# A change to a kernel

A Trainium2 kernel in Tile for eight cores. Each change is traced through the code before it is run; then its result is given, and at the end why.

## The inputs

From the reference program:

~~~python
D_MODEL = 1024
BATCH = 1
SEQ = 128
DEPTH = 2
DEC_BATCH = 1
DEC_SEQ = 1024
PAST_LEN = 256
GRID_W = 64
N_MIXERS = 2
N_HYENA = (DEPTH + 1) // 2
N_MLA = DEPTH // 2
EPS = 1e-6
HY_WIDTH = D_MODEL
SHORT_CONV = 3
FILTER_BANDS = 16
FILTER_EMB = 1 + 2 * FILTER_BANDS
FILTER_HIDDEN = 64
FAST_DECAY_PCT = 0.3
SLOW_DECAY_PCT = 1.5
DECAY_TARGET = 1e-2
N_HEADS = 16
Q_LORA = 384
KV_LORA = 256
QK_NOPE = 64
QK_ROPE = 32
V_HEAD = 64
ROPE_THETA = 10000.0
Q_BLOCK = 128
MLA_IN = Q_LORA + KV_LORA + QK_ROPE + N_HEADS * V_HEAD
kernel_name = 'hybrid_hyena_mla_diffusion_step'
_drawn_inputs = setup_float32
def setup_float32(seed: int = 0) -> dict:
    key = jax.random.key(0)
    ks = iter(jax.random.split(key, 40))
    f32 = jnp.float32
    def nrm(shape, s=1.0):
        return jax.random.normal(next(ks), shape, f32) * s
    D = D_MODEL
    return {
        'x_prompt': nrm((BATCH, SEQ, D)),
        'x_sample': nrm((DEC_BATCH, DEC_SEQ, D)),
        'cache_ckv': nrm((DEC_BATCH, N_MLA, PAST_LEN, KV_LORA)),
        'cache_kpe': nrm((DEC_BATCH, N_MLA, PAST_LEN, QK_ROPE)),
        'c': nrm((DEC_BATCH, D)),
        'c_ctx': nrm((D,)),
        'norm_w': 1.0 + nrm((DEPTH, D), 0.02),
        'ada_w': nrm((DEPTH, D, 3 * D), 0.5 * D ** -0.5),
        'ada_b': nrm((DEPTH, 3 * D), 0.02),
        'hy_w_in': nrm((N_HYENA, D, 4 * HY_WIDTH), D ** -0.5),
        'hy_conv_w': nrm((N_HYENA, SHORT_CONV, 3 * HY_WIDTH), 0.5),
        'hy_conv_b': nrm((N_HYENA, 3 * HY_WIDTH), 0.02),
        'hy_f_w1': nrm((N_HYENA, FILTER_EMB, FILTER_HIDDEN), FILTER_EMB ** -0.5),
        'hy_f_b1': nrm((N_HYENA, FILTER_HIDDEN), 0.02),
        'hy_f_freq': 1.0 + nrm((N_HYENA, FILTER_HIDDEN), 0.1),
        'hy_f_w2': nrm((N_HYENA, FILTER_HIDDEN, FILTER_HIDDEN), FILTER_HIDDEN ** -0.5),
        'hy_f_b2': nrm((N_HYENA, FILTER_HIDDEN), 0.02),
        'hy_f_w3': nrm((N_HYENA, FILTER_HIDDEN, 2 * HY_WIDTH), FILTER_HIDDEN ** -0.5),
        'hy_f_bias': nrm((N_HYENA, HY_WIDTH), 0.1),
        'hy_w_out': nrm((N_HYENA, HY_WIDTH, D), HY_WIDTH ** -0.5),
        'mla_w_in': nrm((N_MLA, D, MLA_IN), D ** -0.5),
        'mla_q_norm': 1.0 + nrm((N_MLA, Q_LORA), 0.02),
        'mla_w_qb': nrm((N_MLA, Q_LORA, N_HEADS * (QK_NOPE + QK_ROPE)), Q_LORA ** -0.5),
        'mla_kv_norm': 1.0 + nrm((N_MLA, KV_LORA), 0.02),
        'mla_w_kvb': nrm((N_MLA, KV_LORA, N_HEADS * (QK_NOPE + V_HEAD)), KV_LORA ** -0.5),
        'mla_w_o': nrm((N_MLA, N_HEADS * V_HEAD, D), (N_HEADS * V_HEAD) ** -0.5),
        'final_norm': 1.0 + nrm((D,), 0.02),
    }
def setup_float32(seed=0):
    import zlib
    import numpy as np
    out = dict(_drawn_inputs(seed))
    spreads = {}
    factors = {'cache_ckv': 8.0,
     'cache_kpe': 8.0,
     'norm_w': 2.977,
     'hy_conv_b': 8.0,
     'hy_f_b1': 8.0,
     'hy_f_freq': 8.0,
     'hy_f_b2': 8.0,
     'hy_f_bias': 3.347,
     'mla_q_norm': 8.0,
     'mla_kv_norm': 7.321,
     'final_norm': 7.588}
    for name, (base, spread) in spreads.items():
        noise = np.random.default_rng([zlib.crc32(name.encode()), seed]).standard_normal(out[name].shape)
        drawn = base * np.exp(spread * noise) if base else spread * noise
        out[name] = __import__('jax').numpy.asarray(drawn.astype(out[name].dtype))
    for name, factor in factors.items():
        out[name] = (out[name] * factor).astype(out[name].dtype)
    return out
def setup_inputs():
    return {k: jnp.asarray(v).astype(jnp.bfloat16) for k, v in setup_float32(0).items()}
~~~

## The kernel

This version passes the check below. Parts that the changes do not touch are left out, as marked.

~~~python
import math
import ml_dtypes
import numpy as np
import concourse.bass as bass
from concourse import mybir
from concourse.kernels.custom_comms.operand import get_peer_info
from concourse.libnrt import PhysicalAddress, logical_to_physical_core_id
from concourse.kernels.custom_comms.mesh import tile_mesh_allgather_device, tile_mesh_alltoall_device
AF = mybir.ActivationFunctionType
ALU = mybir.AluOpType
AX = mybir.AxisListType
BF = mybir.dt.bfloat16
H = mybir.dt.float16
F32 = mybir.dt.float32
G8 = [list(range(8))]
# ... lines 16 to 27 left out
def _consts():
# ... lines 29 to 47 left out
    P = np.stack(
        [
            np.cos(angp(k)) / 16.0,
            np.sin(angp(ks)) / 16.0,
            (np.cos(angp(k)) * wp).T,
            (np.sin(angp(ks)) * wp).T,
# ... lines 54 to 60 left out
    ex = np.zeros((128, 128))
    ex[:, 0] = (-1.0) ** t
    ex[0, :] = (-1.0) ** k
    P = np.concatenate([P, ex[None]])
# ... lines 65 to 67 left out
    def feats(L):
        f32 = np.float32
        tt = np.linspace(0.0, 1.0, L, dtype=f32)[:, None]
        w = (f32(2.0 * math.pi / L) * np.arange(L, dtype=f32))[:, None]
        bands = np.linspace(1e-4, 15, 16, dtype=f32)[None, :]
        z = np.concatenate([tt, np.cos(bands * w), -np.sin(bands * w)], axis=-1).astype(np.float32)
        return z.T
    z = np.concatenate([feats(1024), feats(128)], axis=1)
    z0 = z.astype(bf16)
    z1 = (z - z0.astype(np.float32)).astype(bf16)
    z2 = (z - z0.astype(np.float32) - z1.astype(np.float32)).astype(bf16)
    c["ZF"] = np.concatenate([z0, z1, z2], axis=0)
    mx = math.log(1e-2) / 0.3
    mn = math.log(1e-2) / 1.5
    d = np.abs(np.linspace(mn, mx, 1024, dtype=np.float32)).reshape(8, 128)
    tt = np.concatenate([np.linspace(0.0, 1.0, 1024, dtype=np.float32), np.linspace(0.0, 1.0, 128, dtype=np.float32)])
    c["DC"] = np.exp(-tt[None, None, :] * d[:, :, None]).astype(np.float16)
    inv = (10000.0 ** (-np.arange(0, 16, 2, dtype=np.float32) / 16.0)).astype(np.float32)
    tok = np.arange(1024)
    ar = (tok // 64)[:, None] * inv
# ... lines 88 to 96 stand in the diff
        own[r, :, :, 16:80] = cs[:, :, r * 64 : r * 64 + 64].transpose(1, 0, 2)
        own[r, :, :, 80:144] = cs[:, :, 512 + r * 64 : 576 + r * 64].transpose(1, 0, 2)
    c["CO"] = own
    return c
def kernel(tc, ins, outs):
    nc = tc.nc
    V, S, T, P = nc.vector, nc.scalar, nc.tensor, nc.gpsimd
    C = {k: nc.inline_tensor(v, name="cst" + k) for k, v in _consts().items()}
    pid = nc.partition_id()
# ... lines 106 to 109 left out
    with tc.sbuf_pool(name="main", bufs=1) as sb:
        def tl(shape, dt, name):
            return sb.tile(shape, dt, name=name)
        s1cm = tc.sbuf_pool(name="ph1", bufs=1)
# ... lines 114 to 119 left out
        IH = tl([128, 128], H, "IH")
# ... lines 121 to 132 left out
        wkv = tl([128, 2, 256], BF, "wkv")
# ... lines 134 to 138 left out
        def late_loads():
            for t_ in range(2):
                nc.sync.dma_start(
                    out=coT[64 + 32 * t_ : 96 + 32 * t_], in_=C["CO"][bass.ds(pid, 1), :, t_, :].rearrange("a p t -> (a p) t")
                )
            nc.sync.dma_start(out=wqb[:], in_=ins["mla_w_qb"][0].rearrange("(k p) n -> p k n", p=128))
            nc.sync.dma_start(out=wkv[:], in_=ins["mla_w_kvb"][0].rearrange("(k p) n -> p k n", p=128))
            nc.sync.dma_start(out=cck[:], in_=ins["cache_ckv"][0, 0].rearrange("(a p) d -> p a d", p=128))
            nc.sync.dma_start(out=ckp[:], in_=ins["cache_kpe"][0, 0].rearrange("(a p) d -> p a d", p=128))
        def tab(nm):
            t_ = s1.tile([128, 4, 4, 512], H, name=nm, tag="tab", bufs=2)
            nc.sync.dma_start(out=t_[:], in_=C[nm][:])
            return t_
# ... lines 152 to 174 left out
        ident = IH[:]
# ... lines 176 to 194 left out
        with tc.psum_pool(name="ps1", bufs=8) as ps:
            def pb(shape, dt, name):
                return ps.tile(shape, dt, name=name, tag="b")
            pv = pb([128, 38], BF, "pv")
            T.transpose(pv[:], small[:], identb[0:38, 0:38])
            V.tensor_copy(out=IH[:], in_=identb)
            V.tensor_copy(out=vecs[:, 0:38], in_=pv[:])
            sc = tl([128, 8, 2], H, "sc")
            S.activation(
                sc[:].rearrange("p k c -> p c k"), vecs[:, 0:16].rearrange("p (c k) -> p c k", c=2), AF.Silu
            )
            def ada_mine(l):
                pa = pb([128, 3, 2], F32, "pa")
                for b in range(3):
                    for k in range(8):
                        T.matmul(
                            pa[:, b, :], lhsT=adaw[l][:, k, b * 128 : (b + 1) * 128], rhs=sc[:, k, :],
# ... lines 212 to 215 left out
                V.tensor_tensor(out=am[:], in0=pa[:], in1=ab.unsqueeze(2).to_broadcast([128, 3, 2]), op=ALU.add)
# ... lines 217 to 222 left out
            def ada_mods(l):
                agv = ag[l][:].rearrange("p r (b c) -> p r b c", b=3)
                for cnd in range(2):
# ... lines 226 to 228 left out
                    V.scalar_tensor_tensor(
                        out=A[:, l, cnd, :], in0=mods[:, l, cnd, 8:16], scalar=1.0,
                        in1=vecs[:, rows["nw"] + 8 * l : rows["nw"] + 8 * l + 8], op0=ALU.add, op1=ALU.mult,
# ... lines 232 to 247 left out
            def sq(i):
                src, n_ = own[i]
                jk = s1.tile([128, 1024], BF, name="jk", bufs=1)
                S.activation(
                    jk[0:n_, 0:512], src[:, 0:512], AF.Square, scale=1.0 / 32, accum_out=ss[0:n_, 2 * i : 2 * i + 1]
# ... lines 253 to 257 left out
                P.tensor_scalar(
                    rr[0:n_, i : i + 1], ss[0:n_, 2 * i : 2 * i + 1], ss[0:n_, 2 * i + 1 : 2 * i + 2], EPS,
                    op0=ALU.add, op1=ALU.add,
                )
                P.tensor_tensor(out=rr[0:n_, i : i + 1], in0=rr[0:n_, i : i + 1], in1=mhalf[0:n_], op=ALU.pow)
            def nt(i):
                src, n_ = own[i]
                xh = s1.tile([80, 1024], H, name="xh", tag="xh", bufs=2)
                V.tensor_scalar(xh[0:n_], src[:], rr[0:n_, i : i + 1], None, op0=ALU.mult)
                px = pb([128, 8, 80], H, "px")
                for k in range(8):
                    T.transpose(px[:, k, 0:n_], xh[0:n_, k * 128 : (k + 1) * 128], ident[0:n_, 0:n_])
# ... lines 270 to 276 left out
            def warm(n_):
                p = pb([128, 512], F32, "pf")
                for _ in range(n_):
                    T.matmul(p[:], lhsT=win[:, 0, 2, :], rhs=win[:, 0:4, 2, :], start=True, stop=True)
# ... lines 281 to 335 left out
            n0 = cc.remote_dma_broadcast_einops(f3(hg[0]), f2(hm[0]), remote_sem=cc.sems[1], repeat=pat)
# ... lines 337 to 414 left out
            cc.wait_inc(cc.sems[1], n0, acquire=[f3(hg[0])])
# ... lines 416 to 439 left out
            La(0, 5), La(1, 5), La(2, 5), pev(2, 0), mkwins(slice(1, 2)), Lv(0), Lv(1), Lv(2), L2s(0), L2s(1), L2s(2)
# ... lines 441 to 444 left out
            pv2 = pb([128, 17], BF, "pv")
# ... lines 446 to 451 left out
            for i in range(6):
                V.tensor_scalar(dg[:, i, :], ident, nrm[:, i : i + 1], None, op0=ALU.mult)
# ... lines 454 to 457 left out
            for a in range(2):
                V.tensor_tensor(
                    out=uv[:, a, :], in0=z[:, 0:512], in1=z[:, 1023:511:-1], op=(ALU.add, ALU.subtract)[a]
# ... lines 461 to 463 left out
            TI = [s1.tile([128, 2, 4, 512], H, name="TI%d" % i, tag="hg%d" % w) for i, w in enumerate((80, 64))]
# ... lines 465 to 469 left out
            for i in range(4):
                p = pb([128, 4, 128], F32, "pf")
                for j in range(4):
                    cs_ = slice(j * 128, (j + 1) * 128)
# ... lines 474 to 479 left out
                S.copy(out=ffT[:, i], in_=p[:])
# ... lines 481 to 491 left out
            S.copy(out=e512[0:1], in_=pe[:])
# ... lines 493 to 495 left out
            def spectrum(gs):
                for g, src, par, ri, edge in gs:
                    p = pb([128, 4, 128], F32, "pf")
                    for i in range(4):
                        for kt in range(4):
                            T.matmul(
                                p[:, i, :], lhsT=TH[:, g, kt, i * 128 : (i + 1) * 128], rhs=ffT[:, src, kt, :],
                                start=(kt == 0), stop=(kt == 3 and edge is None),
                            )
                        if edge is not None:
                            T.matmul(p[:, i, :], lhsT=PT[:, 8, :], rhs=e512[:, edge, :], start=False, stop=True)
                    S.copy(out=HH[:, par, ri], in_=p[:])
# ... lines 508 to 510 left out
            for kt in range(4):
                T.matmul(p[:], lhsT=altc, rhs=ffT[:, 0, kt, :], start=(kt == 0), stop=False)
# ... lines 513 to 516 left out
            for i in range(2):
                p = pb([128, 4, 128], H, "pf")
                for j in range(4):
                    T.transpose(p[:, j, :], uv[:, i, j * 128 : (j + 1) * 128], ident)
# ... lines 521 to 523 left out
            T.transpose(p[:], z[:, 1026:1154], ident)
# ... lines 525 to 529 left out
            S.copy(out=Hp[:, 0:2, :], in_=p[:])
# ... lines 531 to 536 left out
            m1 = s1.tile([128, 2, 512], H, name="m1", tag="xh", bufs=2)
            m2 = s1.tile([128, 2, 512], H, name="m2", tag="xh", bufs=2)
            def forward(g, src, par, ri):
                p = pb([128, 4, 128], F32, "pf")
                for i in range(4):
                    for kt in range(4):
                        T.matmul(
                            p[:, i, :], lhsT=TF[:, g, kt, i * 128 : (i + 1) * 128], rhs=uvT[:, src, kt, :],
                            start=(kt == 0), stop=(kt == 3),
                        )
                S.copy(out=ZZ[:, par, ri, :], in_=p[:].rearrange("p i c -> p (i c)"))
            def product(par):
# ... lines 549 to 555 left out
                V.tensor_tensor(out=yv[:, 1, :], in0=m1[:, 1, :], in1=m2[:, 0, :], op=ALU.add)
# ... lines 557 to 562 left out
            S.copy(out=Zp[:], in_=pz[:])
# ... lines 564 to 569 left out
            P.tensor_tensor(out=Yp[:, 1, :], in0=Yp[:, 2, :], in1=Yp[:, 3, :], op=ALU.add)
# ... lines 571 to 580 left out
            pP = [pb([128, 256], F32, "pf") for _ in range(2)]
# ... lines 582 to 591 left out
            hv = [slice(256 * a, 256 * a + 256) for a in range(2)]
            for j in range(2):
                inv(pQ, slice(0, 512), ((1, 1), (0, 2)), j)
                if j:
                    S.copy(out=Qs[:], in_=pQ[:])
                for a in range(2):
                    inv(pP[a], hv[a], ((0, 0), (1, 3)), j)
            for a in range(2):
                cs_ = hv[a]
                for h in range(2):
                    t0 = 256 * a if h == 0 else 256 - 256 * a
                    r0 = t0 // 64
                    yo = yy[:, 0, cs_] if h == 0 else yy[:, 1, ::-1][:, cs_]
                    V.tensor_tensor(out=yo, in0=pP[a][:], in1=Qs[:, cs_], op=(ALU.add, ALU.subtract)[h])
                    V.tensor_tensor(
                        out=snd[:, r0 : r0 + 4, 16 + 64 * h : 80 + 64 * h],
# ... lines 608 to 610 left out
            warm(7)
# ... lines 612 to 619 left out
            def mkbig(i, l, c0, cp):
                for cnd, o, w in ((1, 0, 16), (0, 16, 128)):
                    src = A[:, 1, cnd, :] if c0 is None else mods[:, l, cnd, c0 : c0 + 8]
                    cp(
                        out=big[:, i, :, o : o + w], in_=src.unsqueeze(2).to_broadcast([128, 8, w])
                    )
            shq = tl([128, 8, 2], H, "shq")
            V.tensor_copy(out=shq[:].rearrange("p k c -> p c k"), in_=mods[:, 1, :, 0:8])
            mkbig(0, 0, 16, V.tensor_copy), mkbig(1, 1, None, V.tensor_copy), mkbig(3, 1, 16, S.copy)
        s1cm.__exit__(None, None, None)
        latecm = tc.sbuf_pool(name="late", bufs=1)
        late = latecm.__enter__()
# ... lines 632 to 641 stand in the diff
        kvg = tl2([128, 8, 3, 144], H, "kvg")
        qg = tl2([128, 8, 3, 144], H, "qg")
        sg2 = tl2([128, 8, 144], H, "sg2")
        groups = ((0, 80), (80, 64))
        gb = tl2([80, 1024], H, "gb")
        gall = tl2([128, 1024], H, "gall")
        x1t = tl2([80, 1024], H, "x1t")
        K = tl2([128, 2, 1408], H, "K")
        Q = tl2([128, 2, 1152], H, "Q")
# ... lines 651 to 658 stand in the diff
        cc = cccm.__enter__()
        minek = tl2([128, 3, 144], H, "minek")
        P.memset(minek[:, 2, :], 0.0)
# ... lines 662 to 668 stand in the diff
        )
        wqs = tl2([128, 3, 192], H, "wqs")
# ... lines 671 to 687 stand in the diff
        s2 = s2cm.__enter__()
        pvcm = tc.psum_pool(name="psv", bufs=1)
        psv = pvcm.__enter__()
        pscm = tc.psum_pool(name="ps2", bufs=1)
        ps = pscm.__enter__()
        nv = [0]
        def pb(shape, dt, name, tag="s"):
            if tag[0] == "v":
                if tag == "v":
                    nv[0] += 1
                    tag = "va" if nv[0] % 2 else "vb"
                return psv.tile(shape, dt, name=name, tag=tag, bufs=1)
            tag = tag if tag in ("lo", "hi") else "s"
            return ps.tile(shape, dt, name=name, tag=tag, bufs=6 if tag == "s" else 3)
        def relayout(name):
            nonlocal pscm, ps
            pscm.__exit__(None, None, None)
# ... lines 705 to 713 stand in the diff
                T.transpose(p[:, d, a * 128 : (a + 1) * 128], cck[:, a, d * 128 : (d + 1) * 128], identb)
        V.tensor_copy(out=cT[:], in_=p[:])
        p = pb([128, 256], BF, "pt")
        for a in range(2):
# ... lines 718 to 723 stand in the diff
            for k in range(8):
                T.matmul(
                    pbq[:, i, :] if i < 5 else pbq[64:128, i, :], lhsT=lw[i](k) if i < 5 else wrk[:, k, :],
                    rhs=shq[:, k, :], start=(k == 0), stop=(k == 7),
                )
        bq = s2.tile([128, 6, 144], F32, name="bq", tag="tg")
        for r_, sl in ((slice(0, 128), slice(0, 5)), (slice(64, 128), slice(5, 6))):
            for cnd, o, w in ((1, 0, 16), (0, 16, 128)):
                S.copy(
# ... lines 733 to 735 left out
        warm(1)
        xa = s2.tile([128, 8, 144], H, name="xa")
        sq = s2.tile([128, 8, 144], BF, name="sq")
# ... lines 739 to 742 left out
        def grow(dst, o, w, h):
            p = pb([128, 4, 128], F32, "po", "s")
            for j in range(4):
                T.matmul(p[0:w, j, :], lhsT=big[:, 3, 4 * h + j, o : o + w], rhs=ident, start=True, stop=True)
            return lambda: S.copy(out=dst[:, h * 512 : (h + 1) * 512], in_=p[0:w].rearrange("p j c -> p (j c)"))
        def xrow():
            p = pb([128, 8, 128], H, "po", "s")
            for k in range(8):
                T.transpose(p[0:80, k, :], x1T[:, k, 0:80], ident)
            return lambda: S.copy(out=x1t[:], in_=p[0:80].rearrange("p k c -> p (k c)"))
        for mp in range(4):
            p = pb([128, 2, 144], F32, "po", "x")
            ms = slice(2 * mp, 2 * mp + 2)
# ... lines 756 to 763 left out
            xg = s2.tile([128, 2, 144], H, name="xg", bufs=2)
            V.tensor_tensor(out=xg[:], in0=p[:], in1=big[:, 0, ms, :], op=ALU.mult)
            V.tensor_tensor(out=x1T[:, ms, :], in0=xg[:], in1=xoT[:, ms, :], op=ALU.add)
# ... lines 767 to 769 left out
            if mp == 1:
                mkbig(2, 1, 0, S.copy)
# ... lines 772 to 785 left out
        def rstd(out, p, n):
            S.activation(out, p, AF.Ln, scale=1.0 / n, bias=epsc[:])
            S.activation(out, out, AF.Exp, scale=-0.5)
        r1 = s2.tile([128, 144], F32, name="r1")
        r1b = s2.tile([128, 144], H, name="r1b")
        rstd(r1[:], pss[:], 1024)
        lat = {}
        def lat_fin(key, p, i0, nt):
            t_ = lat[key] = s2.tile([128, nt, 144], F32, name="l" + key, tag="gg" if key == "kn" else "lqn")
            V.tensor_tensor(out=t_[:], in0=p[:], in1=r1[:].unsqueeze(1).to_broadcast([128, nt, 144]), op=ALU.mult)
            V.tensor_tensor(out=t_[:], in0=t_[:], in1=bq[:, i0 : i0 + nt, :], op=ALU.add)
            sq_ = s2.tile([128, nt, 144], BF, name="sq" + key)
            S.activation(sq_[:], t_[:], AF.Square)
            return sq_
        S.copy(out=r1b[:], in_=r1[:])
        sqq = lat_fin("qn", plq, 0, 3)
        sqk = lat_fin("kn", plk, 3, 2)
        h2h = [s2.tile([128, 4, 144], H, name="h2%d" % hf) for hf in range(2)]
        def h2_(hf, E_):
            ms = slice(4 * hf, 4 * hf + 4)
            E_.tensor_tensor(
                out=h2h[hf][:], in0=xa[:, ms, :], in1=r1b[:].unsqueeze(1).to_broadcast([128, 4, 144]), op=ALU.mult
            )
            E_.tensor_tensor(out=h2h[hf][:], in0=h2h[hf][:], in1=big[:, 2, ms, :], op=ALU.add)
        h2_(0, P)
        def gate(mp, tag="x"):
            p = pb([128, 2, 144], F32, "po", tag)
            for i in range(2):
                m = 2 * mp + i
                mm(p[:, i, :], lambda k: wmg[:, k, m * 128 : (m + 1) * 128])
            return lambda: S.copy(out=gg[:, 2 * mp : 2 * mp + 2, :], in_=p[:])
        def gate_max():
            P.tensor_scalar(tg[:], gg[:], -80.0, None, op0=ALU.max)
        def gate_fin(i):
            hv = slice(4 * (i % 2), 4 * (i % 2) + 4)
            if i < 6:
                kw = dict(bias=1.0) if i // 2 == 1 else dict(scale=-1.0)
                S.activation(tg[:, hv], tg[:, hv], AF.Ln if i // 2 == 1 else AF.Exp, **kw)
            else:
                P.tensor_tensor(out=sg2[:], in0=tg[:], in1=gg[:], op=ALU.mult)
        mineq = s2.tile([128, 3, 144], H, name="mineq")
# ... lines 827 to 829 left out
        if True:
            def lat_r(key, sq_, nt):
# ... lines 832 to 834 left out
                r = s2.tile([128, 144], F32, name="r" + key)
# ... lines 836 to 838 left out
            kr = s2.tile([128, 144], F32, name="kr")
            V.tensor_tensor(out=kr[64:128], in0=plr[64:128], in1=r1[64:128], op=ALU.mult)
            V.tensor_tensor(out=kr[64:128], in0=kr[64:128], in1=bq[64:128, 5, :], op=ALU.add)
            k1 = s2.tile([128, 144], F32, name="k1")
# ... lines 843 to 846 left out
            n1 = cc.remote_dma_broadcast_einops(f3(qg), f2(mineq), remote_sem=cc.sems[1], repeat="R p f -> S p R f")
            V.tensor_copy(out=minek[64:96, 2, :], in_=k1[96:128])
            V.tensor_tensor(out=minek[64:96, 2, :], in0=k1[64:96], in1=minek[64:96, 2, :], op=ALU.add)
# ... lines 850 to 854 left out
            n0 = cc.remote_dma_broadcast_einops(f3(kvg), f2(minek), remote_sem=cc.sems[0], repeat="R p f -> S p R f")
            h2_(1, V)
            gg = s2.tile([128, 8, 144], F32, name="gg", tag="gg")
            tg = s2.tile([128, 8, 144], F32, name="tg", tag="tg")
            grow(gb, 0, 80, 1)(), xrow()()
            warm(7)
            gate(0)()
            cc.wait_inc(cc.sems[1], n1, acquire=[f3(qg)])
            cc.wait_inc(cc.sems[0], n0, acquire=[f3(kvg)])
        cccm.__exit__(None, None, None)
        ya1 = tl2([64, 8, 1024], BF, "ya1")
        for t_ in (wo[0:1, 0, 0:1], fnb[0:1, 0:1]):
            V.tensor_copy(out=t_, in_=minek[0:1, 1, 0:1])
        nc.sync.dma_start(out=wo[:], in_=ins["mla_w_o"][0].rearrange("(k p) n -> p k n", p=128))
        nc.sync.dma_start(out=fnb[:], in_=ins["final_norm"][:].partition_broadcast(128))
        wog = late.tile([128, 8, 1024], H, name="wog", tag="wmg")
        def fold(*ks):
            for k in ks:
                P.tensor_tensor(out=wog[:, k, :], in0=wo[:, k, :], in1=gall[:], op=ALU.mult)
# ... lines 874 to 902 stand in the diff
            E_.tensor_copy(
                out=K[p0 : p0 + 32, h, 0:1024].rearrange("p (r t) -> p r t", r=8), in_=kvg[64:96, :, 2, 16:144]
            )
            if h:
                for g in range(2):
# ... lines 908 to 965 stand in the diff
        def score(i):
            p = sco[i] = ps.tile([128, 1536], F32, name="sc", tag="sc", bufs=2)
            if tiles[i] is None:
                for h in range(2):
                    lo, hi = KQ[h]
                    T.matmul(
                        p[:, 128 * h : 128 * h + 128], lhsT=Q[lo:hi, h, 1024:1152], rhs=K[lo:hi, h, 1280:1408],
                        start=True, stop=True,
                    )
                return
            h, qt = tiles[i]
            lo, hi = KQ[h]
            for k0, kw in KEYS:
                T.matmul(
                    p[:, k0 : k0 + kw], lhsT=Q[lo:hi, h, qt * 128 : (qt + 1) * 128], rhs=K[lo:hi, h, k0 : k0 + kw],
                    start=True, stop=True,
                )
        def soft(i):
            c = col(i)
            e = eS[:, i % 3, :]
            p = sco[i]
            if tiles[i] is None:
                V.tensor_reduce(nm[:, c : c + 2], p[:, 0:256].rearrange("p (n w) -> p n w", n=2), AX.X, ALU.min)
                for j in range(2):
                    cs = slice(128 * j, 128 * j + 128)
                    S.activation(e[:, cs], p[:, cs], AF.Exp, scale=-1.0, bias=nm[:, c + j : c + j + 1])
            else:
                V.tensor_reduce(nm[:, c : c + 1], p[:, 0:1280], AX.X, ALU.min)
                S.activation(e[:], p[:, 0:1280], AF.Exp, scale=-1.0, bias=nm[:, c : c + 1])
            nb = 10 if tiles[i] else 2
            if i < BYDMA:
# ... lines 997 to 1006 stand in the diff
            S.activation(den[n0 : n0 + 64, 0:qw], po[d0 : d0 + 64, c0 : c0 + qw], AF.Ln)
            S.activation(den[n0 : n0 + 64, 0:qw], den[n0 : n0 + 64, 0:qw], AF.Exp, scale=-1.0)
            late_v.append(lambda: norm_v(po, den, c0, h, q0, qw))
        late_v = []
        def norm_v(po, den, c0, h, q0, qw):
            n0 = 0 if h == 0 else 64
            if q0 == 1024:
                dst = o2[0][:, :, 0:16]
# ... lines 1015 to 1019 left out
            V.tensor_tensor(
                out=dst[n0 : n0 + 64], in0=po[n0 : n0 + 64, c0 : c0 + qw].rearrange("p (r t) -> p r t", r=nr),
                in1=den[n0 : n0 + 64, 0:qw].rearrange("p (r t) -> p r t", r=nr), op=ALU.mult,
            )
        def pv(i):
            if tiles[i] is None:
                po = pb([128, 256], F32, "pv", "va")
                for h in range(2):
                    T.matmul(
                        po[:, 128 * h : 128 * h + 128], lhsT=VV[:, 10, 2 * h : 2 * h + 2, :], rhs=eT[:, i % 4, h, :],
                        start=True, stop=True,
                    )
                return lambda: [norm(po, 128 * h, h, 1024, 128) for h in range(2)]
# ... lines 1033 to 1039 stand in the diff
                    po[:, 128 * j : 128 * j + 128], lhsT=VV[:, kt, 2 * h : 2 * h + 2, :], rhs=eT[:, i % 4, kt, :],
                    start=(kt == 0), stop=(kt == 9),
                )
# ... lines 1043 to 1090 stand in the diff
                fin()
                fresh.extend(late_v[n_:])
            return fin
        fresh = []
# ... lines 1095 to 1112 stand in the diff
        r2 = [s3.tile([128, 8, w], H, name="r2%d" % gi) for gi, (o, w) in enumerate(groups)]
        og = [s3.tile([128, 8, w], H, name="og%d" % gi) for gi, (o, w) in enumerate(groups)]
        ya = [wout[0:80], ya1[:]]
        yb = [s3.tile([w, 1024], BF, name="y%d" % gi) for gi, (o, w) in enumerate(groups)]
        jk = s3.tile([80, 1024], BF, name="jk")
        x2 = s3.tile([80, 1024], F32, name="x2")
        sts = [s3.tile([w, 3], F32, name="sts%d" % gi) for gi, (o, w) in enumerate(groups)]
        a2a = "R P S F -> S P R F"
        with tc.collective(
            replica_groups=G8, shared_outs=[r2[0][:], r2[1][:], ya[0], ya[1]], sems=4
        ) as cc:
# ... lines 1124 to 1126 left out
            def to_first(slot, dst, src):
                for arm in tc.SwitchCoreId([E.Pool], n=256):
# ... lines 1129 to 1137 left out
                    if rank == 0:
                        cc.wait_inc(cc.sems[slot], sum(m.bit_count() for m in masks[1:]), acquire=[dst])
                    else:
                        cc.remote_dma(
                            dst[:, rank], src, remote_sem=cc.sems[slot], pid=pas[0].pnc, routing_id=pas[0].rid,
                            dma_engine_mask=masks[rank],
                        )
            def store(*pieces):
                for arm in tc.SwitchCoreId([E.SP], n=256):
                    if arm.logical % 8 == 0:
                        for dst, own, got in pieces:
                            dv = dst.rearrange("(r p) d -> p r d", r=8)
                            nc.sync.dma_start(out=dv[:, 0], in_=own)
                        for dst, own, got in pieces:
                            dv = dst.rearrange("(r p) d -> p r d", r=8)
                            nc.sync.dma_start(out=dv[:, 1:8], in_=got[:, 1:8])
# ... lines 1154 to 1156 left out
            def rms(gi, parts, mid=None):
                w = groups[gi][1]
                t_ = sts[gi]
                for src, c_, a_ in parts:
                    S.activation(jk[0:w, c_], src, AF.Square, scale=1.0 / 32, accum_out=t_[:, a_ : a_ + 1])
                    if mid and a_ < 2:
                        mid(a_)
                V.scalar_tensor_tensor(
                    out=t_[:, 0:1], in0=t_[:, 0:1], scalar=t_[:, 1:2], in1=t_[:, 2:3], op0=ALU.add, op1=ALU.add
# ... lines 1166 to 1168 left out
                S.activation(t_[:, 0:1], t_[:, 0:1], AF.Ln, bias=epsc[0:w])
                S.activation(t_[:, 0:1], t_[:, 0:1], AF.Exp, scale=-0.5)
            w0 = groups[0][1]
            pf0 = s3.tile([80, 1024], H, name="pf0", tag="pf")
            pw = {}
            CH = (slice(0, 512), slice(512, 768), slice(768, 1024))
            def t0_mm(c_):
                p = pb([w0, 512], F32, "pw", "lo")
                pw[c_.start] = p[:, 0 : c_.stop - c_.start]
                for k in range(8):
                    T.matmul(pw[c_.start], lhsT=og[0][:, k, :], rhs=wo[:, k, c_], start=(k == 0), stop=(k == 7))
            def t0_res(c_):
                V.tensor_tensor(out=x2[:, c_], in0=pw[c_.start], in1=gb[:, c_], op=ALU.mult)
                V.tensor_tensor(out=x2[:, c_], in0=x2[:, c_], in1=x1t[:, c_], op=ALU.add)
                P.tensor_tensor(out=pf0[:, c_], in0=x2[:, c_], in1=fnb[0:w0, c_], op=ALU.mult)
            def t0_norm():
                rms(0, [(x2[:, c_], c_, n_) for n_, c_ in enumerate(CH)])
                V.tensor_scalar(yb[0][:], pf0[:], sts[0][:, 0:1], None, op0=ALU.mult)
            flush()
# ... lines 1188 to 1198 stand in the diff
            ogate(0)
# ... lines 1200 to 1205 stand in the diff
            p1 = {c_.start: t_[:, 0 : c_.stop - c_.start] for c_, t_ in zip(CH, p1t)}
            for k in range(8):
                c_ = [c_ for c_ in CH if c_.start <= 128 * k < c_.stop][0]
                o = 128 * k - c_.start
                T.matmul(
                    p1[c_.start][:, o : o + 128], lhsT=x1T[:, k, 80:144], rhs=ident, start=(o == 0), stop=False,
                )
            t0_res(CH[0])
# ... lines 1214 to 1221 left out
            store(
                (outs[1][0][0:512, :], yb[0][16:80, :], ya[0][16:80]), (outs[0][0], yb[0][0:16, :], ya[0][0:16])
            )
            pf1 = s3.tile([64, 1024], H, name="pf1", tag="pf")
# ... lines 1226 to 1228 left out
            rms(1, [(p1[c_.start], c_, n_) for n_, c_ in enumerate(CH)], pf1_)
            V.tensor_scalar(yb[1][:], pf1[:], sts[1][:, 0:1], None, op0=ALU.mult)
            to_first(3, ya[1], yb[1][:])
            store((outs[1][0][512:1024, :], yb[1][:], ya[1]))
# ... lines 1233 to 1237 left out
~~~

## The check

Each version is built for the chip and then run in the instruction-level simulator with its race detector on. The run must end, and the outputs must be finite and agree with the reference within bounds. A version can fail by a data race, a semaphore race, a deadlock, NaN or inf, wrong values, a read of memory that it has not written, or a refusal by the build. The simulator fills memory that was never written with NaN and refuses most reads of bytes that still belong to an earlier tile. Tile gives a tile its slot at its first write; tiles of one tag take their slots in the order in which the code first writes them, while other ready work may be reordered; a deadlock over slots is found when the kernel is built.

## Change 1, to the kernel above

~~~diff
--- before.py
+++ after.py
@@ -88,9 +88,7 @@
     ac = (tok % 64)[:, None] * inv
     a32 = np.concatenate([ar, ar, ac, ac], axis=1).T
     cs = np.stack([np.cos(a32), np.sin(a32)]).astype(np.float32)
-    csr = np.zeros((96, 2, 1024), np.float32)
-    csr[0:32] = csr[64:96] = cs.transpose(1, 0, 2) / -math.sqrt(96.0)
-    c["CS"] = csr
+    c["CS"] = np.concatenate([cs[0], cs[1]] * 2) / np.float32(-math.sqrt(96.0))
     own = np.zeros((8, 32, 2, 144), np.float32)
     own[:, :, 0, 0:16] = 1.0
     for r in range(8):
@@ -632,10 +630,10 @@
         def tl2(shape, dt, name):
             return late.tile(shape, dt, name=name)
         wmg = late.tile([128, 8, 1024], BF, name="wmg", tag="wmg")
-        csT = late.tile([96, 2, 1024], F32, name="csT", tag="csT")
+        csT = late.tile([128, 1024], F32, name="csT", tag="csT")
         wo = tl2([128, 8, 1024], BF, "wo")
         fnb = tl2([128, 1024], BF, "fnb")
-        for t_ in (csT[0:1, 0, 0:1], wmg[0:1, 0, 0:1]):
+        for t_ in (csT[0:1, 0:1], wmg[0:1, 0, 0:1]):
             V.tensor_copy(out=t_, in_=rcv[0:1, 0, 0:1])
         nc.sync.dma_start(out=csT[:], in_=C["CS"][:])
         nc.sync.dma_start(out=wmg[:], in_=ins["mla_w_in"][0][:, 672:1696].rearrange("(k p) n -> p k n", p=128))
@@ -651,8 +649,7 @@
         VV = tl2([128, 11, 4, 64], H, "VV")
         cT = tl2([128, 2, 256], H, "cT")
         wkn = tl2([128, 2, 128], BF, "wkn")
-        wqn = tl2([128, 3, 128], H, "wqn")
-        wqr = tl2([128, 2, 3, 96], H, "wqr")
+        wqh = tl2([128, 2, 3, 128], H, "wqh")
         f2 = lambda t_: t_[:].rearrange("p s t -> p (s t)")
         f3 = lambda t_: t_[:].rearrange("p r s t -> p r (s t)")
         cccm = tc.collective(replica_groups=G8, shared_outs=[f3(kvg), f3(qg)], sems=2)
@@ -662,7 +659,6 @@
         P.memset(VV[:, :, 1:3, :], 1.0)
         P.memset(K[32:64, 1, :], 0.0)
         P.memset(Q[32:64, 1, :], 0.0)
-        P.memset(wqr[:, :, :, 32:64], 0.0)
         P.tensor_copy(
             out=wkn[:].rearrange("p k (h c) -> p k h c", h=2),
             in_=wkv[:].rearrange("p k (h c) -> p k h c", h=2)[:, :, :, 0:64],
@@ -671,17 +667,18 @@
         for k in range(3):
             P.tensor_scalar(wqs[:, k, :], wqb[:, k, :], vec("qn", k), None, op0=ALU.mult)
         wq4 = wqs[:].rearrange("p k (h c) -> p k h c", h=2)
-        P.tensor_copy(out=wqn[:].rearrange("p k (h c) -> p k h c", h=2), in_=wq4[:, :, :, 0:64])
         for h in range(2):
-            c0 = 64 - 64 * h
-            P.tensor_copy(out=wqr[:, 0, :, c0 : c0 + 32], in_=wq4[:, :, h, 64:96])
+            n0, c0 = 64 * h, 64 - 64 * h
+            P.tensor_copy(out=wqh[:, h, :, n0 : n0 + 64], in_=wq4[:, :, h, 0:64])
+            P.tensor_copy(out=wqh[:, h, :, c0 : c0 + 32], in_=wq4[:, :, h, 64:96])
+            c0 += 32
             for g in range(2):
                 P.tensor_scalar(
-                    wqr[:, 1, :, c0 + 16 * g : c0 + 16 * g + 8], wq4[:, :, h, 72 + 16 * g : 80 + 16 * g], -1.0, None,
+                    wqh[:, h, :, c0 + 16 * g : c0 + 16 * g + 8], wq4[:, :, h, 72 + 16 * g : 80 + 16 * g], -1.0, None,
                     op0=ALU.mult,
                 )
                 P.tensor_copy(
-                    out=wqr[:, 1, :, c0 + 16 * g + 8 : c0 + 16 * g + 16], in_=wq4[:, :, h, 64 + 16 * g : 72 + 16 * g]
+                    out=wqh[:, h, :, c0 + 16 * g + 8 : c0 + 16 * g + 16], in_=wq4[:, :, h, 64 + 16 * g : 72 + 16 * g]
                 )
         S.preload_act_table_set("natural_log_exp_and_others")
         s2cm = tc.sbuf_pool(name="ph2", bufs=1)
@@ -705,9 +702,32 @@
             pscm = tc.psum_pool(name=name, bufs=1)
             ps = pscm.__enter__()
         def warm(n_, tag="s"):
-            p = pb([128, 512], F32, "pt", tag)
+            p = pb([128, 512], F32, "pt") if tag == "s" else ps.tile([128, 512], F32, name="pt", tag=tag, bufs=2)
             for _ in range(n_):
                 T.matmul(p[:], lhsT=IH[:], rhs=PT[:, 0:4, :], start=True, stop=True)
+        def ksl(slot, o, w):
+            if o < 1024:
+                return kvg[:, o // 128 : (o + w) // 128, slot, 16:144]
+            if o < 1280:
+                return cT[:, slot, o - 1024 : o - 1024 + w]
+            return kvg[:, :, slot, 0:16]
+        def kexp(parts, tag):
+            p = pb([128, 512], F32, "pt", tag)
+            o0 = parts[0][0]
+            w0 = sum(w for _, w in parts)
+            for o, w in parts:
+                for k in range(2):
+                    T.matmul(
+                        p[:, o - o0 : o - o0 + w], lhsT=wkn[:, k, :], rhs=ksl(k, o, w), start=(k == 0), stop=(k == 1)
+                    )
+            return p, o0, w0
+        def kput(pk, h, eng):
+            p, o0, w0 = pk
+            r = slice(64 * h, 64 * h + 64)
+            if eng is S:
+                S.copy(out=K[r, h, o0 : o0 + w0], in_=p[r, 0:w0])
+            else:
+                V.tensor_copy(out=K[r, h, o0 : o0 + w0], in_=p[r, 0:w0])
         p = pb([128, 2, 256], BF, "pt")
         for a in range(2):
             for d in range(2):
@@ -718,6 +738,16 @@
             T.transpose(p[64:96, a * 128 : (a + 1) * 128], ckp[:, a, :], identb)
         V.tensor_copy(out=K[64:96, 0, 1024:1280], in_=p[64:96, :])
         V.tensor_copy(out=K[0:32, 1, 1024:1280], in_=p[64:96, :])
+        pk = kexp(((1024, 256),), "s")
+        kput(pk, 0, S), kput(pk, 1, V)
+        p = pb([128, 2, 2, 64], F32, "pt")
+        for i in range(2):
+            for k in range(2):
+                T.matmul(
+                    p[:, i], lhsT=cT[:, k, 128 * i : 128 * i + 128],
+                    rhs=wkv[:].rearrange("p k (h c) -> p k h c", h=2)[:, k, :, 64:128], start=(k == 0), stop=(k == 1),
+                )
+        V.tensor_copy(out=VV[:, 8:10, 0:4:3, :], in_=p[:])
         lw = [lambda k, i=i: wmi[:, k, i * 128 : (i + 1) * 128] for i in range(5)]
         pbq = pb([128, 6, 2], F32, "pt")
         for i in range(6):
@@ -874,29 +904,6 @@
         o2 = [tl2([128, 8, w], H, "o2%d" % i) for i, (o, w) in enumerate(groups)]
         s3 = late
         stg = s3.tile([128, 3, 128], H, name="stg")
-        def ksl(slot, o, w):
-            if o < 1024:
-                return kvg[:, o // 128 : (o + w) // 128, slot, 16:144]
-            if o < 1280:
-                return cT[:, slot, o - 1024 : o - 1024 + w]
-            return kvg[:, :, slot, 0:16]
-        def kexp(parts, tag):
-            p = pb([128, 512], F32, "pt", tag)
-            o0 = parts[0][0]
-            w0 = sum(w for _, w in parts)
-            for o, w in parts:
-                for k in range(2):
-                    T.matmul(
-                        p[:, o - o0 : o - o0 + w], lhsT=wkn[:, k, :], rhs=ksl(k, o, w), start=(k == 0), stop=(k == 1)
-                    )
-            return p, o0, w0
-        def kput(pk, h, eng):
-            p, o0, w0 = pk
-            r = slice(64 * h, 64 * h + 64)
-            if eng is S:
-                S.copy(out=K[r, h, o0 : o0 + w0], in_=p[r, 0:w0])
-            else:
-                V.tensor_copy(out=K[r, h, o0 : o0 + w0], in_=p[r, 0:w0])
         def krope(h):
             p0 = 64 - 64 * h
             E_ = P if h else V
@@ -908,58 +915,63 @@
                     p0 = 64 - 64 * g
                     P.tensor_copy(out=K[p0 : p0 + 32, g, 1280:1408], in_=stg[64:96, 2, :])
         scale = 1.0 / math.sqrt(96.0)
-        qt1 = s2.tile([96, 2, 512], H, name="qt1")
+        qt1 = s2.tile([128, 512], H, name="qt1")
+        qt2 = s2.tile([128, 512], H, name="qt2")
         qsl = {0: (16, 64), 512: (80, 64), 1024: (0, 16)}
-        def qexp(o, w, tag):
+        def qmm(out, h, o):
             c0, cw = qsl[o]
+            for k in range(3):
+                T.matmul(out, lhsT=wqh[:, h, k, :], rhs=qg[:, :, k, c0 : c0 + cw], start=(k == 0), stop=(k == 2))
+        def qset(h, o, tag):
             p = pb([128, 512], F32, "pt", tag)
-            for k in range(3):
-                T.matmul(p[:, 0:w], lhsT=wqn[:, k, :], rhs=qg[:, :, k, c0 : c0 + cw], start=(k == 0), stop=(k == 2))
-            S.activation(Q[0:64, 0, o : o + w], p[0:64, 0:w], AF.Copy, scale=-scale)
-            S.activation(Q[64:128, 1, o : o + w], p[64:128, 0:w], AF.Copy, scale=-scale)
-        def qrope(o, w, tag, js=(0, 1)):
-            c0, cw = qsl[o]
-            got = {}
-            for j in js:
-                p = pb([96, 512], F32, "pt", tag)
-                for k in range(3):
-                    T.matmul(
-                        p[:, 0:w], lhsT=wqr[:, j, k, :], rhs=qg[:, :, k, c0 : c0 + cw], start=(k == 0), stop=(k == 2)
-                    )
-                got[j] = p
+            qmm(p[:], h, o)
             def fin():
-                if o == 1024:
-                    for h in range(2):
-                        p0 = 64 - 64 * h
-                        V.tensor_scalar(
-                            Q[p0 : p0 + 32, h, o : o + w], got[0][p0 : p0 + 32, 0:w], -scale, None, op0=ALU.mult
-                        )
-                    return
-                for j, p in got.items():
-                    V.tensor_tensor(out=qt1[:, j, :], in0=p[:], in1=csT[:, j, o : o + w], op=ALU.mult)
-                if js[-1] == 1:
-                    for h in range(2):
-                        p0 = 64 - 64 * h
-                        (P if o or h else V).tensor_tensor(
-                            out=Q[p0 : p0 + 32, h, o : o + w], in0=qt1[p0 : p0 + 32, 0, :],
-                            in1=qt1[p0 : p0 + 32, 1, :], op=ALU.add,
-                        )
+                n0, r0 = 64 * h, 64 - 64 * h
+                t_ = slice(o, o + 512)
+                V.tensor_tensor(out=qt1[r0 : r0 + 64, :], in0=p[r0 : r0 + 64, :], in1=csT[r0 : r0 + 64, t_], op=ALU.mult)
+                S.activation(Q[n0 : n0 + 64, h, t_], p[n0 : n0 + 64, :], AF.Copy, scale=-scale)
+                E_ = P if o or h else V
+                E_.tensor_copy(out=qt2[r0 : r0 + 32, :], in_=qt1[r0 + 32 : r0 + 64, :])
+                E_.tensor_tensor(
+                    out=Q[r0 : r0 + 32, h, t_], in0=qt1[r0 : r0 + 32, :], in1=qt2[r0 : r0 + 32, :], op=ALU.add
+                )
             return fin
         wvv = wkv[:].rearrange("p k (h c) -> p k h c", h=2)
-        def vexp(k0):
-            kts = list(range(k0, min(k0 + 4, 11)))
-            p = pb([128, 4, 2, 64], F32, "pt", "va")
-            for i, kt in enumerate(kts):
-                for k in range(2):
-                    T.matmul(
-                        p[:, i], lhsT=ksl(k, kt * 128, 128) if kt < 10 else stg[:, k, :], rhs=wvv[:, k, :, 64:128], start=(k == 0), stop=(k == 1)
-                    )
-            S.copy(out=VV[:, k0 : k0 + len(kts), 0:4:3, :], in_=p[:, 0 : len(kts)])
+        def vmm(out, kt):
+            for k in range(2):
+                T.matmul(
+                    out, lhsT=ksl(k, kt * 128, 128) if kt < 10 else stg[:, k, :], rhs=wvv[:, k, :, 64:128],
+                    start=(k == 0), stop=(k == 1),
+                )
+        def vexp(k0, tag):
+            p = pb([128, 4, 2, 64], F32, "pt", tag)
+            for i in range(4):
+                vmm(p[:, i], k0 + i)
+            return lambda: S.copy(out=VV[:, k0 : k0 + 4, 0:4:3, :], in_=p[:])
+        def prompt_ops(tag):
+            p = pb([128, 4, 128], F32, "pt", tag)
+            for k in range(2):
+                T.matmul(p[:, 0, :], lhsT=wkn[:, k, :], rhs=stg[:, k, :], start=(k == 0), stop=(k == 1))
+            for h in range(2):
+                qmm(p[:, 1 + h, :], h, 1024)
+            vmm(p[:, 3, :], 10)
+            def fin():
+                for h in range(2):
+                    n0, r0 = 64 * h, 64 - 64 * h
+                    V.tensor_scalar(
+                        Q[r0 : r0 + 32, h, 1024:1152], p[r0 : r0 + 32, 1 + h, :], -scale, None, op0=ALU.mult
+                    )
+                for h in range(2):
+                    n0 = 64 * h
+                    S.copy(out=K[n0 : n0 + 64, h, 1280:1408], in_=p[n0 : n0 + 64, 0, :])
+                    S.activation(Q[n0 : n0 + 64, h, 1024:1152], p[n0 : n0 + 64, 1 + h, :], AF.Copy, scale=-scale)
+                S.copy(out=VV[:, 10, 0:4:3, :], in_=p[:, 3, :].rearrange("p (h c) -> p h c", h=2))
+            return fin
         nm = s3.tile([128, 18], F32, name="nm")
         KQ = [(0, 96), (0, 128)]
         tiles = [(h, 4 * g + j) for g in range(2) for h in range(2) for j in range(4)]
-        tiles.insert(8, None)
-        col = lambda i: i if i < 9 else i + 1
+        tiles.insert(6, None)
+        col = lambda i: i if i < 7 else i + 1
         blkpo = {}
         sco = {}
         KEYS = ((0, 512), (512, 512), (1024, 256))
@@ -997,10 +1009,15 @@
                 nc.sync.dma_start_transpose(out=eT[:, i % 4, 0:nb, :], in_=e[:, 0 : 128 * nb])
         def turn(i):
             for g in range(2):
-                p = tp[i][g]
-                for k in range(5):
-                    T.transpose(p[:, k, :], eS[:, i % 3, (5 * g + k) * 128 : (5 * g + k + 1) * 128], ident)
-                (V.tensor_copy if g else S.copy)(out=eT[:, i % 4, 5 * g : 5 * g + 5, :], in_=p[:])
+                if i == 16 or g == 0:
+                    p = ps.tile([128, 10, 128], H, name="pt", tag="sc", bufs=2)
+                for k in range(5 * g, 5 * g + 5):
+                    T.transpose(p[:, k, :], eS[:, i % 3, k * 128 : k * 128 + 128], ident)
+                gs = slice(5 * g, 5 * g + 5)
+                if i == 16:
+                    (V.tensor_copy if g else S.copy)(out=eT[:, i % 4, gs, :], in_=p[:, gs, :])
+            if i < 16:
+                V.tensor_copy(out=eT[:, i % 4], in_=p[:])
         def norm(po, c0, h, q0, qw):
             n0, d0 = (0, 64) if h == 0 else (64, 0)
             den = s3.tile([128, 512], F32, name="den", tag="den", bufs=2)
@@ -1033,7 +1050,7 @@
             h, qt = tiles[i]
             j = qt % 4
             if j == 0:
-                blkpo[h, qt // 4] = pb([128, 512], F32, "pv", "vb" if h == (qt < 4) else "va")
+                blkpo[h, qt // 4] = pb([128, 512], F32, "pv", "vb" if h else "va")
             po = blkpo[h, qt // 4]
             for kt in range(10):
                 T.matmul(
@@ -1043,48 +1060,44 @@
             if i >= 13:
                 return (lambda: norm(po, 128 * (j - 1), h, 128 * (qt - 1), 256)) if j % 2 else None
             return (lambda: norm(po, 0, h, 512 * (qt // 4), 512)) if j == 3 else None
-        relayout("ps3")
-        qexp(0, 512, "lo")
-        fin_q = qrope(0, 512, "lo")
+        fin_q = qset(0, 0, "s")
         fin_q(), krope(0)
-        pk = [kexp(((0, 512),), "hi"), kexp(((512, 512),), "hi"), kexp(((1024, 256), (1280, 128)), "hi")]
-        kput(pk[0], 0, S), kput(pk[1], 0, S), kput(pk[2], 0, V)
+        warm(2)
+        pk = [kexp(((0, 512),), "va"), kexp(((512, 512),), "vb")]
+        kput(pk[0], 0, S), kput(pk[1], 0, S)
         P.tensor_copy(
             out=stg[:].rearrange("p j (r t) -> p j r t", r=8), in_=kvg[:, :, :, 0:16].rearrange("p r j t -> p j r t")
         )
         krope(1)
-        kput(pk[2], 1, S), kput(pk[0], 1, S), kput(pk[1], 1, S)
+        kput(pk[0], 1, S), kput(pk[1], 1, S)
         relayout("ps4")
         eS = sb.tile([128, 3, 1280], H, name="eS", tag="big")
         eT = sb.tile([128, 4, 10, 128], H, name="eT", tag="wmi")
         LAG, BYDMA = 4, 15
         sides = {
-            0: [lambda: vexp(0)],
-            1: [lambda: vexp(4)],
-            2: [lambda: vexp(8)],
-            3: [lambda: qexp(512, 512, "vb"), lambda: gate_max()],
-            4: [lambda: qrope(512, 512, "vb", (0,))],
-            5: [lambda: qrope(512, 512, "vb", (1,)), lambda: gate_fin(0)],
-            6: [lambda: qexp(1024, 128, "vb"), lambda: gate_fin(1)],
-            7: [lambda: qrope(1024, 128, "vb", (0,)), lambda: gate_fin(2)],
+            0: [lambda: qset(1, 0, "va"), lambda: vexp(0, "vb")],
+            1: [lambda: vexp(4, "va"), lambda: gate(1, "vb")],
+            2: [lambda: prompt_ops("va"), lambda: gate(2, "vb")],
+            3: [lambda: gate(3, "vb"), lambda: gate_max()],
+            4: [lambda: qset(0, 512, "vb")],
+            5: [lambda: qset(1, 512, "vb"), lambda: gate_fin(0)],
+            6: [lambda: gate_fin(1)],
+            7: [lambda: states("vb"), lambda: gate_fin(2)],
             8: [lambda: fold(0, 1, 2, 3)],
             9: [lambda: gate_fin(3)],
-            10: [lambda: gate_fin(4), lambda: states(0), lambda: fold(4, 5, 6, 7)],
-            11: [lambda: gate_fin(5), lambda: states(1)],
+            10: [lambda: gate_fin(4), lambda: fold(4, 5, 6, 7)],
+            11: [lambda: gate_fin(5)],
             12: [lambda: gate_fin(6)],
-            14: [lambda: states(2)],
         }
-        after = {i: [lambda i=i: gate(i + 1, "vb")] for i in range(3)}
         def step(i, norm_now=True):
             score(i)
             fin = pv(i - LAG) if i >= LAG else None
             post = [f() for f in sides.get(i, ())]
-            post += [f() for f in after.get(i, ())]
             soft(i)
             for f in post:
                 if f:
                     f()
-            flush(len(fresh) if i not in (12, 13) else 0)
+            flush(len(fresh) if i != 11 else 0)
             fresh[:] = []
             if fin and norm_now:
                 n_ = len(late_v)
@@ -1095,18 +1108,17 @@
         def flush(keep=0):
             while len(late_v) > keep:
                 late_v.pop(0)()
-        def states(d):
-            slot, cw = ((0, 128), (1, 128), (2, 32))[d]
-            p0 = 64 if slot == 2 else 0
-            p = pb([128, 128], H, "pt", "va")
-            T.transpose(p[:, 0:cw], stg[p0 : p0 + cw, slot, :], ident[p0 : p0 + cw, p0 : p0 + cw])
+        def states(tag):
+            p = pb([128, 288], H, "pt", tag)
+            for slot, p0, cw in ((0, 0, 128), (1, 0, 128), (2, 64, 32)):
+                T.transpose(
+                    p[:, 128 * slot : 128 * slot + cw], stg[p0 : p0 + cw, slot, :], ident[p0 : p0 + cw, p0 : p0 + cw]
+                )
             def fin():
-                sto = s3.tile([128, 128], BF, name="sto%d" % d)
-                V.tensor_copy(out=sto[:, 0:cw], in_=p[:, 0:cw])
-                if slot < 2:
-                    nc.sync.dma_start(out=outs[2][0, 0][:, slot * 128 : (slot + 1) * 128], in_=sto[:])
-                else:
-                    nc.sync.dma_start(out=outs[3][0, 0], in_=sto[:, 0:32])
+                sto = s3.tile([128, 288], BF, name="sto")
+                V.tensor_copy(out=sto[:], in_=p[:])
+                nc.sync.dma_start(out=outs[2][0, 0], in_=sto[:, 0:256])
+                nc.sync.dma_start(out=outs[3][0, 0], in_=sto[:, 256:288])
             return fin
         for i in range(15):
             step(i)
@@ -1188,11 +1200,9 @@
             send(0)
             step(15)
             fin3 = step(16, False)
-            relayout("ps5")
-            tp = {i: [pb([128, 5, 128], H, "pt", t_) for _ in range(2)] for i, t_ in ((16, "lo"), (15, "hi"))}
             pv(13), turn(15)
             fin4 = pv(14)
-            turn(16), warm(1, "lo"), pv(15), warm(4, "hi")
+            turn(16), warm(1, "sc"), pv(15), warm(4, "sc")
             fin3(), fin4()
             fin5 = pv(16)
             flush(len(late_v) - 1)
@@ -1200,6 +1210,7 @@
             flush()
             fin5(), flush()
             send(1)
+            relayout("ps5")
             for c_ in CH:
                 t0_mm(c_)
             p1t = [pb([64, 512], F32, "p1", "hi") for n_ in range(3)]
~~~

### Trace

1. Hunks, in the diff's order.
- `c["CS"]`: from (96, 2, 1024) to (128, 1024), blocks cos, sin, cos, sin.
- `csT`: [128, 1024] F32, with its touch copy re-indexed.
- `wqn` and `wqr` are replaced by `wqh` [128, 2, 3, 128]; the `wqr` memset is dropped.
- `wqh` is filled by Pool copies.
- `warm`: tags other than "s" take `ps.tile(..., bufs=2)`. `ksl`, `kexp`, `kput` move up.
- The cache part of K (columns 1024:1280) and VV rows 8:10 are computed early, in "s" banks.
- `qset`, `qmm`, `vmm`, `vexp`, `prompt_ops` replace `qexp`, `qrope` and the old `vexp`; `qt1` is reshaped and `qt2` added.
- `tiles.insert(6, None)` and a new `col`.
- `turn` uses "sc" tiles.
- `blkpo` tags: h=1 takes "vb", h=0 takes "va".
- "ps3" is removed; `sides` is rewritten, `after` is deleted, the flush rule changes.
- `states` is merged into one call.
- The tail: `tp` is gone and `relayout("ps5")` comes after `send(1)`.

2. CS and the rotation. Rows 0:32 and 64:96 hold cos, 32:64 and 96:128 hold sin, all over -sqrt(96). For h=0, `n0, c0 = 0, 64`: columns 0:64 nope, 64:96 raw rope, and after `c0 += 32` columns 96:128 rotated, g=0 filling 96:112 and g=1 112:128. For h=1: 64:128 nope, 0:32 raw, 32:64 rotated. All 128 columns are written, so the lost memset leaves no hole.

3. `qset(0, 0, "s")`: r0=64. `qt1[64:128] = p[64:128] * csT[64:128, 0:512]` gives raw·cos and rotated·sin. `qt2[64:96]` takes `qt1[96:128]`, and both inputs of the add start at partition 64, so the two-quadrant hang described for VectorE in the Trainium skill (the VectorE page) does not apply. For h=1, r0=0, and Pool does the move and the add. Does a Pool read meet another core's write? The copy reads qt1, which VectorE wrote; the add reads qt2 in the partitions the copy wrote, and these are tile dependencies that Tile tracks. Pool touches only SBUF here. Q rows 32:64 of h=1 stay zero by `P.memset(Q[32:64, 1, :], 0.0)`. Closed.

4. Early cache work. `cT` is written by `V.tensor_copy(out=cT[:], in_=p[:])` before `kexp(((1024, 256),), "s")`; `wkn` is filled earlier. `kput` writes K rows 0:64 for h=0 and 64:128 for h=1. The VV product is [128, 2, 2, 64] F32, 1 KiB, within one bank. `VV[:, 8:10, 0:4:3, :]` matches it. Both "s" tiles are read at once, so their slots are freed.

5. Banks. "ps2": 6 for "s" plus "va" and "vb" make 8. "ps4": two "sc" tiles of 6 KiB are 6 banks, plus 2. "ps5": 3 "lo", 3 "hi", plus 2. `turn`'s [128, 10, 128] H is 2560 bytes; transpose k starts at 256k, so none crosses the 2 KiB line at k=8.

6. Tiles: 0-3 are h0 qt0-3; 4, 5, 7, 8 are h1 qt0-3; 6 is the prompt; 9-12 are h0 qt4-7; 13-16 are h1 qt4-7. `col(6)`=6 uses columns 6 and 7, `col(7)`=8, `col(16)`=17; `nm` has 18. Scores 4, 6, 9 and 13 need `qset(1,0)` at step 0, `prompt_ops` at 2, `qset(0,512)` at 4 and `qset(1,512)` at 5. All come earlier.

7. "va" and "vb" turnover. "va": steps 0, 1, 2, then h0's block from pv(0) at step 4 to pv(3) at step 7. Its `norm_v` is queued at the end of 7, kept at 8 because `fresh` has one entry, and emitted at 9. pv(6) takes "va" at 10 and its two entries go at 11 through `i != 11 else 0`. pv(9) takes it at 13. "vb": `states` at 7, h1's block from 8 to 12, `norm_v` emitted at 14, and pv(13) after step 16. No tile is first written ahead of its predecessor's last read in program order.

8. `prompt_ops` writes four 128-column groups into one bank, each completed before the next starts. The Trainium skill (the PSUM page) says a first matmul clears written bits, not data, so finished groups keep their values. `stg` is written by Pool before step 0.

9. Tail. The "sc" order is score 15, score 16, turn 15, two tiles for turn 16, then the warms. Each waits on a soft or a copy already emitted. In `turn(16)` each tile is copied only over `gs`, the half it wrote. No cycle appears.

10. Gate sides. Does `gate_max` still run after all four pieces of `gg` exist? `gate(mp)` issues matmuls and returns `lambda: S.copy(out=gg[:, 2 * mp : 2 * mp + 2, :], in_=p[:])`. In `step`, `post = [f() for f in sides.get(i, ())]` calls the sides; the returned copies run later, after `soft(i)`, in `for f in post`. By hand: `gate(0)()` writes gg[:, 0:2] before the loop. Step 1 ends with gg[:, 2:4], step 2 with gg[:, 4:6].

11. Step 3 is `[lambda: gate(3, "vb"), lambda: gate_max()]`. The first call issues matmuls and returns the copy. The second executes at once `P.tensor_scalar(tg[:], gg[:], -80.0, None, op0=ALU.max)`, reading all eight columns of `gg`. Only after `soft(3)` is `S.copy` into gg[:, 6:8] emitted. Previously `after` put gate(3) at step 2, one step before `gate_max`, so its copy came first. The new table loses that step.

12. Does something else write gg[:, 6:8] first? `gg` is allocated just before `gate(0)()`, and the only printed writer is `gate`'s copy. The tag is shared with the "kn" latent, 2·144·4 = 1152 bytes, while columns 6:8 are bytes 3456 to 4608 of the slot. Even bytes left there by another tile would not be gg's. Tile keeps these two conflicting accesses of `gg` in program order, so the late copy becomes a write after the read and cannot be moved ahead of it.

13. Consequence: at step 3 Pool reads 1152 bytes per partition of `gg` that this tile has not written. They then feed `gate_fin` on tg[:, 4:8] and `sg2`. No schedule avoids it.

14. Weighing. Layout, banks, slots and score order all close. The certain fault is the read of `gg[:, 6:8]` in `gate_max` ahead of its copy. Depending on what lies in the slot the read meets another tile's data or the NaN fill; as a class it is a read of memory never written, ranked above NaN downstream or wrong values. The forecast is a failure at that read.

Verdict before the run: it reads memory that it has not written, or goes out of bounds (chance of passing: 4 in 100).

### Result

The version read memory that it had not written, or went out of bounds.

~~~text
concourse.bass_interp.WorkerFailure: Worker process crashed during simulation: 1 (exit code 1), 2 (exit code 1), 3 (exit code 1), 4 (exit code 1), 5 (exit code 1), 6 (exit code 1), 7 (exit code 1), 8 (exit code 1)
Worker 1 raised RuntimeError: Attempt to read data for sbuf tensor gg_1377 (id: 135) accessed memory that's potentially conflicting with
- dg_523 (line 449, id: 77)
- ffT_671 (line 467, id: 81)
~~~

## Trying a fix

Steps 10 to 13 found this. `gg_1377` (id 135) is the `gg` of `gate_max`; its unwritten columns 6:8 still hold `dg_523` (line 449, id 77) and `ffT_671` (line 467, id 81). The repair must order `gate_max` after gate(3)'s copy; `post` supplies that within step 3.

~~~diff
--- before.py
+++ after.py
@@ -1079,5 +1079,5 @@
             1: [lambda: vexp(4, "va"), lambda: gate(1, "vb")],
             2: [lambda: prompt_ops("va"), lambda: gate(2, "vb")],
-            3: [lambda: gate(3, "vb"), lambda: gate_max()],
+            3: [lambda: gate(3, "vb"), lambda: gate_max],
             4: [lambda: qset(0, 512, "vb")],
             5: [lambda: qset(1, 512, "vb"), lambda: gate_fin(0)],
~~~

`f()` now returns `gate_max` itself, so `post` holds the copy into `gg[:, 6:8]` and then the maximum, both after `soft(3)`. All of `gg` is then written before it is read, and `gate_fin(0)` first reads `tg` at step 5. No tile, bank or count changes. What remains is a fault in the rearranged blocks or tail that the early stop hid; their banks and slots closed in the trace, so a pass is likely. Chance of passing: 88 in 100.

The patched version passed the check.

The run confirms that all of `gg` is written before `gate_max` reads it and that no fault hidden by the early stop shows in the check; the patched version was not run on a chip. The patch cures the fault: `gate_max` stays in step 3 and is emitted after the copy of `gate(3, "vb")`. It gives up only the place of `gate_max` ahead of `soft(3)` in program order. No printed place needs the same mend.

## Why change 1 failed

The rule comes from the check: most reads of bytes that still belong to an earlier tile are refused, and a deferred copy protects only the readers written after it. Before the change, `after` put gate(3) in step 2, so its copy stood ahead of `gate_max()` in step 3.

A chip would be harmed too: the read takes the old bytes into `tg`, and from there through `gate_fin` into `sg2`. Not run.

The trace in hindsight. The forecast of the trace was right. Steps 10 and 11 decided it, by following the returned copy past `soft(3)` while `gate_max` runs at once. The recount of step 12 holds: two blocks of 144 floats are 1152 bytes, from 3456 to 4608.

Step 7 holds: pv(6) takes "va" in `step(10)`, and the `norm_v` of pv(3), the last read of that slot before it, was emitted in `step(9)`; pv(4) and pv(5) are h=1 tiles on "vb".

The order of the "sc" tiles in step 9 is printed in the diff, while the bodies of `send` and `ogate` are left out; the patched version passed with that tail unchanged. The first result settles what step 14 left open: the slot held bytes of earlier tiles, so the read was refused.

To carry over. When a schedule table holds entries that return a deferred write next to entries that act at once, check for each reader that the deferred write it needs is emitted before it, especially where a second table that ordered them is merged away.
